# A change to a kernel

A Trainium2 kernel in raw Bass. Each change is traced through the code before it is run; then its result is given, and at the end why.

## The inputs

From the reference program:

~~~python
D_MODEL = 1024
BATCH = 1
SEQ = 1024
DEPTH = 1
DEC_BATCH = 8
DEC_SEQ = 16
PAST_LEN = 256
CHUNK = 64
QBLK = 128
H_A = 8
DH_A = 64
FOX_W = H_A * DH_A
H_B = 4
DK_B = 128
DV_B = 256
GLA_K = H_B * DK_B
GLA_V = H_B * DV_B
GLA_RANK = 16
GLA_TAU = 16
D_FF = 2816
CONV_W = 3
PLE_DIM = 256
LN_EPS = 1e-5
ALPHA = (2 * DEPTH) ** 0.25
BETA = (8 * DEPTH) ** -0.25
IN_SIZES = (FOX_W, FOX_W, FOX_W, H_A, GLA_K, GLA_K, GLA_V, GLA_V, GLA_RANK, D_MODEL, D_MODEL)
D_IN = FOX_W * 3 + H_A + GLA_K * 2 + GLA_V * 2 + GLA_RANK + D_MODEL * 2
kernel_name = "fox_gla_convffn_deepnorm_stream_step"
_drawn_inputs = setup_inputs
def setup_inputs(seed: int = 0) -> dict:
    key = jax.random.key(seed)
    ks = jax.random.split(key, 32)
    def nrm(k, shape, scale):
        return jax.random.normal(k, shape, jnp.float32) * scale
    D = D_MODEL
    return {
        "x_prompt": nrm(ks[0], (BATCH, SEQ, D), 1.0),
        "x_sample": nrm(ks[1], (DEC_BATCH, DEC_SEQ, D), 1.0),
        "cache_fox_k": nrm(ks[2], (DEPTH, DEC_BATCH, PAST_LEN, H_A, DH_A), 1.0),
        "cache_fox_v": nrm(ks[3], (DEPTH, DEC_BATCH, PAST_LEN, H_A, DH_A), 1.0),
        "cache_fox_logf": jax.nn.log_sigmoid(nrm(ks[4], (DEPTH, DEC_BATCH, PAST_LEN, H_A), 1.0) + 3.0),
        "state_gla": nrm(ks[5], (DEPTH, DEC_BATCH, H_B, DK_B, DV_B), 0.1),
        "cache_ffn_conv": nrm(ks[6], (DEPTH, DEC_BATCH, CONV_W - 1, 2 * D_FF), 1.0),
        "p_prompt": nrm(ks[7], (DEPTH, BATCH, SEQ, PLE_DIM), 1.0),
        "p_sample": nrm(ks[8], (DEPTH, DEC_BATCH, DEC_SEQ, PLE_DIM), 1.0),
        "w_in": nrm(ks[9], (DEPTH, D, D_IN), D ** -0.5),
        "b_fgate": jax.random.uniform(ks[10], (DEPTH, H_A), jnp.float32, 1.0, 4.0),
        "w_a2": nrm(ks[11], (DEPTH, GLA_RANK, GLA_K), GLA_RANK ** -0.5),
        "b_a2": nrm(ks[12], (DEPTH, GLA_K), 0.1),
        "g_gla": 1.0 + nrm(ks[13], (DEPTH, GLA_V), 0.05),
        "w_a_out": nrm(ks[14], (DEPTH, FOX_W, D), FOX_W ** -0.5),
        "w_b_out": nrm(ks[15], (DEPTH, GLA_V, D), GLA_V ** -0.5),
        "w_o": nrm(ks[16], (DEPTH, D, D), D ** -0.5 * BETA),
        "ln1_g": 1.0 + nrm(ks[17], (DEPTH, D), 0.05),
        "ln1_b": nrm(ks[18], (DEPTH, D), 0.02),
        "w_up": nrm(ks[19], (DEPTH, D, 2 * D_FF), D ** -0.5),
        "conv_w": nrm(ks[20], (DEPTH, CONV_W, 2 * D_FF), CONV_W ** -0.5),
        "conv_b": nrm(ks[21], (DEPTH, 2 * D_FF), 0.02),
        "w_down": nrm(ks[22], (DEPTH, D_FF, D), D_FF ** -0.5 * BETA),
        "ln2_g": 1.0 + nrm(ks[23], (DEPTH, D), 0.05),
        "ln2_b": nrm(ks[24], (DEPTH, D), 0.02),
        "w_pl": nrm(ks[25], (DEPTH, PLE_DIM, D), PLE_DIM ** -0.5 * BETA),
        "w_plg": nrm(ks[26], (DEPTH, D, D), D ** -0.5),
        "ln3_g": 1.0 + nrm(ks[27], (DEPTH, D), 0.05),
        "ln3_b": nrm(ks[28], (DEPTH, D), 0.02),
    }
def setup_inputs(seed=0):
    import zlib
    import numpy as np
    out = dict(_drawn_inputs(seed))
    spreads = {}
    factors = {'cache_fox_logf': 6.366,
     'state_gla': 3.613,
     'g_gla': 6.581,
     'ln1_b': 2.852,
     'conv_b': 6.448,
     'ln2_b': 2.945,
     'ln3_b': 2.741}
    for name, (base, spread) in spreads.items():
        noise = np.random.default_rng([zlib.crc32(name.encode()), seed]).standard_normal(out[name].shape)
        drawn = base * np.exp(spread * noise) if base else spread * noise
        out[name] = __import__('jax').numpy.asarray(drawn.astype(out[name].dtype))
    for name, factor in factors.items():
        out[name] = (out[name] * factor).astype(out[name].dtype)
    return out
~~~

## The kernel

This version passes the check below. Parts that the changes do not touch are left out, as marked.

~~~python
from contextlib import ExitStack
import numpy as np
# ... lines 3 to 8 stand in the diff
AX = mybir.AxisListType
P = 128
D = 1024
KT = D // P
SEQ, DEC_B, DEC_T = 1024, 8, 16
PAST = 256
T = SEQ + DEC_B * DEC_T
NP = SEQ // P
NT = T // P
THIRD = T // 3
H_A, DH = 8, 64
H_B, DK, DV = 4, 128, 256
RANK, TAU = 16, 16
D_FF, PLE = 2816, 256
NC_FF = D_FF // P
LN_EPS = 1e-5
ALPHA = 2.0 ** 0.25
NEG = -1e30
O_Q, O_K, O_V, O_F = 0, 512, 1024, 1536
# ... lines 28 to 35 stand in the diff
C_CAUSAL = C_LEV + 7 * P
C_NEG1 = C_CAUSAL + P
C_NHALF = C_NEG1 + 1
C_BM = C_NHALF + 1
C_ONE = C_BM + DEC_B
C_KEEP = C_ONE + 1
# ... lines 42 to 70 left out
def build(nc, x_prompt, x_sample, cache_fox_k, cache_fox_v, cache_fox_logf, state_gla, cache_ffn_conv,
          p_prompt, p_sample, w_in, b_fgate, w_a2, b_a2, g_gla, w_a_out, w_b_out, w_o, ln1_g, ln1_b,
          w_up, conv_w, conv_b, w_down, ln2_g, ln2_b, w_pl, w_plg, ln3_g, ln3_b, consts,
          y_p, y_s, fk_p, fv_p, fl_p, st_p, cv_p, fk_s, fv_s, fl_s, st_s, cv_s):
    ctx = ExitStack()
# ... lines 76 to 82 stand in the diff
            n = int(np.prod(dims))
            assert off + n <= M_ALL, (off, n)
            v = sb[0:parts, off:off + n]
            if len(dims) == 2:
                v = v.rearrange("p (a b) -> p a b", a=dims[0])
            if len(dims) == 3:
                v = v.rearrange("p (a b c) -> p a b c", a=dims[0], b=dims[1])
            return v
        off = {}
        def place(base, *items):
            for name, n in items:
                off[name] = base
                base += n
            return base
        e0 = place(0, ("keep", C_KEEP + 5), ("cw", 176), ("cacheT", 704), ("cols", 192), ("stat", 256))
        e0 = place(e0, ("ring", W_SLOTS * 1024), ("xT", 9216), ("oaT", 4608))
# ... lines 99 to 110 left out
        eb = place(e0, ("qb", 1152), ("kb", 1152), ("zb", 1152), ("b", 1152), ("qs", 1152), ("X", 2 * 1152),
                   ("ks", 1152), ("AT", 1152), ("vb", 2304), ("St", 768), ("S0", 2048), ("ktok", 1024),
                   ("ksm", 1024), ("qsm", 1152), ("on", 768), ("scan", 1152), ("a1T", 1152), ("wa2", 512),
# ... lines 114 to 129 stand in the diff
        causal = keep[:, C_CAUSAL:C_CAUSAL + P]
        neg1, nhalf, one = keep[:, C_NEG1:C_NEG1 + 1], keep[:, C_NHALF:C_NHALF + 1], keep[:, C_ONE:C_ONE + 1]
        bmask = keep[:, C_BM:C_BM + DEC_B]
# ... lines 133 to 139 left out
        xT = at(off["xT"], KT, T)
        ring = at(off["ring"], W_SLOTS, KT * P).rearrange("p s (k c) -> p s k c", k=KT)
        oaT = at(off["oaT"], 4, T)
# ... lines 143 to 154 left out
        cwT = at(off["cw"], 4, 44)
        cacheT = at(off["cacheT"], 44, 16)
# ... lines 157 to 174 left out
        AT = at(off["AT"], T)
# ... lines 176 to 182 left out
        wa1 = at(off["wa1"], KT, RANK)
        sq = at(off["sq"], 256)
        obT = at(off["obT"], 8, T)
# ... lines 186 to 201 stand in the diff
        def take(pe, key):
            n = len(turn)
            turn[key] = n
            if n >= 4:
                pe.wait_ge(free[n % 4], n // 4)
            return ps[:, n % 4, :]
        def filled(key):
            return full[turn[key] % 4]
        def drained(key):
            return free[turn[key] % 4]
        def count(key):
            return turn[key] // 4 + 1
        def product(eng, key):
            eng.wait_ge(filled(key), count(key))
            return ps[:, turn[key] % 4, :]
        def copied(eng, *keys):
            last = {}
            for k in keys:
                last[turn[k] % 4] = max(last.get(turn[k] % 4, 0), count(k))
            for s, v in last.items():
                eng.wait_ge(free[s], v)
        def past_pe(eng, *keys):
            last = {}
            for k in keys:
# ... lines 226 to 231 stand in the diff
        for j in range(4):
            chunks.append((("qa", j), *w_cols(w_in, O_Q + j * P)))
# ... lines 234 to 244 left out
        for j in range(KT):
            chunks.append((("ga", j), *w_cols(w_in, O_GA + j * P)))
            chunks.append((("gb", j), *w_cols(w_in, O_GB + j * P)))
            chunks.append((("ya", j), *w_cols(w_a_out, j * P, 4)))
            chunks.append((("yb", j), *w_cols(w_b_out, j * P)))
# ... lines 250 to 255 stand in the diff
        def weights(pe, name):
            n = w_index[name]
            pe.wait_ge(w_in_sem[n % W_SLOTS], 16 * (n // W_SLOTS + 1))
# ... lines 259 to 267 left out
        s_s0 = sem("state_in")
# ... lines 269 to 275 stand in the diff
        s_ok = [sem(f"k_stored{i}") for i in range(2)]
        s_ov = sem("v_stored")
# ... lines 278 to 284 stand in the diff
        s_pool = sem("pool_step")
# ... lines 286 to 307 left out
        s_mt = sem("merged_ready")
# ... lines 309 to 311 left out
        s_lrs = sem("ln_rstd_ready")
# ... lines 313 to 331 stand in the diff
            mm, tr = pe.matmul, pe.transpose
            def chain(out, pairs):
                for n, (l, r) in enumerate(pairs):
                    m = mm(out, l, r, start=(n == 0), stop=(n == len(pairs) - 1))
                return m
            def thirds(key, chunk, rhs, kt=KT, lhs=None):
                w = weights(pe, chunk) if lhs is None else lhs
                for g in range(3):
                    o = take(pe, (*key, g))
                    t = slice(g * THIRD, (g + 1) * THIRD)
                    m = chain(o[0:w.shape[-1], 0:THIRD], [(w[:, k, :], rhs[:, k, t]) for k in range(kt)])
                    m.then_inc(filled((*key, g)), 1)
                if chunk is not None:
                    w_last[chunk] = (*key, 2)
# ... lines 346 to 578 left out
            def turn_x1(n):
# ... lines 580 to 583 left out
                m.then_inc(filled(("x1T", n)), 1)
            pe.wait_ge(s_mt, 3 * KT)
            for n in range(NT):
# ... lines 587 to 590 left out
                m.then_inc(filled(("wo", n)), 1)
                if n >= 1:
# ... lines 593 to 604 stand in the diff
                for k in range(KT):
                    m = tr(o[:, k * P:(k + 1) * P], x1[:, n, k * P:(k + 1) * P], ident)
                m.then_inc(filled(("x2T", n)), 1)
                pe.wait_ge(s_pin[n % 2], 16 * (n // 2 + 1))
                o = take(pe, ("pT", n))
                for k in range(2):
                    m = tr(o[:, k * P:(k + 1) * P], pin[:, n % 2, k * P:(k + 1) * P], ident)
# ... lines 612 to 643 stand in the diff
                    embed_turn(n + 1)
                embed(n)
        @block.scalar
        def _(act):
            steps = [0]
            def link(ins):
                steps[0] += 1
                ins.then_inc(s_act, 1)
                act.wait_ge(s_act, steps[0])
            def copy(out, in_, scale=1.0):
                return act.activation(out, in_, ACT.Copy, scale=scale)
# ... lines 655 to 787 left out
            for j in range(KT):
                for g in range(3):
                    n = 3 * j + g
                    if n >= 2:
                        act.wait_ge(s_mt, n - 1)
                    for q, name in enumerate(("ga", "gb")):
                        o = product(act, (name, j, g))
# ... lines 795 to 837 stand in the diff
                    turn_in(n + 1)
                o = product(act, ("pg", n))
                if n >= 2:
                    copied(act, ("pp", n - 2))
                act.activation(sge[:, n % 2, :], o, ACT.Sigmoid).then_inc(drained(("pg", n)), 1)
        @block.vector
        def _(dve):
            steps = [0]
            def link(ins):
                steps[0] += 1
                ins.then_inc(s_dve, 1)
                dve.wait_ge(s_dve, steps[0])
            def stt(out, in0, scalar, in1, op0, op1):
                return dve.scalar_tensor_tensor(out=out, in0=in0, scalar=scalar, in1=in1, op0=op0, op1=op1)
            def rows(ap, n, w):
                return ap.rearrange("p (n w) -> p n w", w=w)[:, 0:n]
# ... lines 854 to 858 left out
            dve.tensor_copy(cwT, o[:, 0:176].rearrange("p (a c) -> p a c", a=4)).then_inc(drained("cwT"), 1)
# ... lines 860 to 886 left out
                dve.tensor_copy(kst[:, n % 2, :], o[:, 0:512]).then_inc(drained(("kt", n)), 1)
# ... lines 888 to 962 left out
            for h in range(H_B):
# ... lines 964 to 1048 left out
                for c in range(4):
                    o = product(dve, ("us", h, c))
                    for b in range(2):
                        v = S0[:, 2 * c + b, :]
                        ins = stt(v, v, dl[:, 8 + 2 * c + b:9 + 2 * c + b], o[:, b * DV:(b + 1) * DV], ALU.mult, ALU.add)
# ... lines 1054 to 1065 left out
            def stats(z):
                q = norms[0] % 4
                for c in range(2):
                    ins = dve.bn_stats(bnst[:, q, c * 6:(c + 1) * 6], z[:, c * 512:(c + 1) * 512])
# ... lines 1070 to 1072 left out
            def normed(z, out, gain, bias):
                q = (norms[0] - 1) % 4
                dve.wait_ge(s_lrs, norms[0])
# ... lines 1076 to 1081 stand in the diff
                o = product(dve, ("wo", n))
                z = x1[:, n, :]
                stt(z, xin[:, n % 2, :], ALPHA, o, ALU.mult, ALU.add).then_inc(drained(("wo", n)), 1)
# ... lines 1085 to 1134 stand in the diff
                    dve.wait_ge(s_oy[n % 3], 16 * (n // 3))
                z = z3[:, n % 3, :]
                dve.tensor_tensor(z, o, sge[:, n % 2, :], ALU.mult).then_inc(drained(("pp", n)), 1)
# ... lines 1138 to 1140 left out
                normed(z, z, g3, b3).then_inc(s_y, 1)
        @block.gpsimd
        def _(pool):
# ... lines 1144 to 1151 left out
            for n in range(NT):
                copied(pool, ("kt", n))
                dst = rows_p(fk_p)[n * P:(n + 1) * P, :] if n < NP else rows_s(fk_s)
# ... lines 1155 to 1194 left out
            for j in range(KT):
                for g in range(3):
                    n = 3 * j + g
                    copied(pool, ("ya", j, g), ("yb", j, g))
                    pool.tensor_tensor(mT[:, j, g * THIRD:(g + 1) * THIRD], sg[:, n % 2, 2, :], sg[:, n % 2, 3, :], ALU.add)\
                        .then_inc(s_mt, 1)
            norms = [0]
            def row_rstd():
                i = norms[0]
                q = i % 4
                norms[0] += 1
                pool.wait_ge(s_var, i + 1)
# ... lines 1207 to 1236 stand in the diff
                dst = y_p[0, n * P:(n + 1) * P, :] if n < NP else y_s.rearrange("b t d -> (b t) d")
# ... lines 1238 to 1245 stand in the diff
            pool.wait_ge(s_ol, 32)
        @block.sync
        def _(sp):
            def load(n):
                name, src, kt = chunks[n]
                if n >= W_SLOTS:
                    past_pe(sp, w_last[chunks[n - W_SLOTS][0]])
                sp.dma_start(ring[:, n % W_SLOTS, 0:kt, :], src).then_inc(w_in_sem[n % W_SLOTS], 16)
            def tokens(p_, s_, n):
                return p_[n * P:(n + 1) * P, :] if n < NP else s_.rearrange("b t d -> (b t) d")
            def bcast(v, dst, s):
                sp.dma_start(dst, v.partition_broadcast(P)).then_inc(s, 16)
            sp.dma_start(keep, consts[:, 0:C_KEEP]).then_inc(s_const, 16)
            for n in range(3):
                sp.dma_start(xs[:, n, :], tokens(x_prompt[0], x_sample, n)).then_inc(s_x[n % 3], 16)
            with nc.allow_non_contiguous_dma(reason="small columns"):
                sp.dma_start(bfg, b_fgate.rearrange("o h -> h o")).then_inc(s_small, 16)
                sp.dma_start(wf, w_in[0].rearrange("(k p) n -> p k n", p=P)[:, :, O_F:O_F + H_A]).then_inc(s_small, 16)
                sp.dma_start(cvst, cache_ffn_conv[0].rearrange("b r c -> (b r) c")).then_inc(s_cv, 16)
                sp.dma_start(cwst[:, 0:3, :], conv_w[0].rearrange("j (c p) -> c j p", p=P)).then_inc(s_cv, 16)
                sp.dma_start(cwst[:, 3, :], conv_b[0].rearrange("(c p) -> c p", p=P)).then_inc(s_cv, 16)
# ... lines 1267 to 1280 left out
            for b in range(DEC_B):
                if b >= 2:
                    past_pe(sp, ("spv", b - 2))
                for dst, src in ((kp, cache_fox_k), (vp, cache_fox_v)):
                    sp.dma_start(dst[:, b % 2, :].rearrange("p (n c) -> p n c", n=2),
                                 src[0, b].rearrange("(n p) h d -> p n (h d)", p=P)).then_inc(s_kv[b % 2], 16)
            copied(sp, ("soT", DEC_B - 1), ("soT", DEC_B - 2), ("spv", DEC_B - 1))
            sp.dma_start(wa2, w_a2[0]).then_inc(s_b, 16)
            with nc.allow_non_contiguous_dma(reason="16 columns"):
                sp.dma_start(wa1, w_in[0].rearrange("(k p) n -> p k n", p=P)[:, :, O_A1:O_A1 + RANK]).then_inc(s_b, 16)
            sp.dma_start(scanm, consts[:, C_SCAN:C_ALL]).then_inc(s_b, 16)
            first_up = w_index[("uv", 0)]
            for n in range(16, first_up + 4):
                load(n)
                if n == w_index[("yb", 1)]:
# ... lines 1296 to 1323 stand in the diff
_INS = ["x_prompt", "x_sample", "cache_fox_k", "cache_fox_v", "cache_fox_logf", "state_gla", "cache_ffn_conv",
# ... lines 1325 to 1346 left out
~~~

## The check

Each version is built for the chip and then run in the instruction-level simulator with its race detector on. The run must end, and the outputs must be finite and agree with the reference within bounds. A version can fail by a data race, a semaphore race, a deadlock, NaN or inf, wrong values, a read of memory that it has not written, or a refusal by the build. The simulator fills memory that was never written with NaN and refuses most reads of bytes that still belong to an earlier tile. The race detector takes semaphore waits and drains, with what follows from them, as order. Queue order serves between TensorE's matmuls and transposes, except in the row-tile case below; on another engine it does not order a compute instruction's write after an earlier compute instruction's read, whatever the distance. It also counts as data races, when nothing orders them, two engines on one PSUM bank and 32-partition quadrant, reads included; two matmuls from different row tiles of one tiling mode into one bank and quadrant; and two Pool instructions in which different Q7 cores both read or both write the same 16 partitions, the cores being counted from each operand's start partition. A wait on an engine's compute instruction covers its earlier compute instructions. Most reads of SBUF or PSUM bytes last written under another tensor's name are refused, padding included.

## Change 1, to the kernel above

~~~diff
--- before.py
+++ after.py
@@ -3,6 +3,7 @@
 import concourse.bass as bass
 from concourse import mybir
 F32 = mybir.dt.float32
+F32R = mybir.dt.float32r
 U32 = mybir.dt.uint32
 ALU = mybir.AluOpType
 ACT = mybir.ActivationFunctionType
@@ -28,8 +29,6 @@
 O_QB, O_KB, O_VB, O_RB = 1544, 2056, 2568, 3592
 O_A1, O_GA, O_GB = 4616, 4632, 5656
 HALVES = [64, 32, 16, 8, 4, 2, 1]
-FF_GROUPS = [8, 8, 6]
-GROUP_STARTS = [sum(FF_GROUPS[:g]) for g in range(len(FF_GROUPS) + 1)]
 W_SLOTS = 4
 C_ID = 0
 C_LEV = C_ID + P
@@ -76,7 +75,8 @@
     with ctx:
         def sem(name):
             return ctx.enter_context(nc.semaphore(name))
-        M_ALL = 52900
+        M_ALL = 53200
+        SB_BASE = (nc.sbuf_base + 31) // 32 * 32
         sb = ctx.enter_context(nc.sbuf_tensor("sb", [P, M_ALL], F32))
         ps = ctx.enter_context(nc.psum_tensor("ps", [P, 4, 1024], F32))
         def at(off, *dims, parts=P):
@@ -114,16 +114,29 @@
                    ("wa1", 128), ("sq", 256))
         assert eb <= off["obT"], (eb, off["obT"])
         place(e0, ("mT", 9216), ("wo", 8192), ("sg", 4 * 384 * 2))
-        off["x1T"], off["x1"] = off["xT"], off["obT"]
-        place(off["oaT"], ("xin", 2048), ("g1", 1024), ("b1", 1024))
-        place(e0, ("hT", 9216), ("wd", 8192), ("U", 4680))
-        assert off["U"] + 4680 <= off["x1"]
-        place(off["oaT"], ("y", 2340), ("cn", 72), ("cno", 512))
-        off["plg"] = off["x1T"]
-        place(off["U"], ("g2", 1024), ("b2", 1024), ("g3", 1024), ("b3", 1024))
-        place(off["oaT"], ("pl", 2048))
-        place(off["oaT"] + 3072, ("pin", 512), ("pT", 512))
-        place(off["hT"], ("x2T", 2048), ("sge", 2048), ("z3", 3072))
+        off["x1"] = off["obT"]
+        place(off["sg"], ("xin", 2048), ("g1", 1024), ("b1", 1024))
+        assert off["b1"] + 1024 <= off["x1"]
+        off["x1h"], off["x1l"] = off["xT"], off["mT"]
+        off["hh"], off["hl"] = off["oaT"], off["oaT"] + 2304
+        ee = place(off["wo"], ("ringh", 4096), ("wdr", 2048), ("wdh", 2048), ("U", 2344), ("y", 2344), ("cn", 72),
+                   ("cno", 256))
+        assert ee <= off["x1"]
+        off["plgr"], off["plgh"] = off["x1h"], off["x1l"]
+        off["plr"], off["plh"] = off["oaT"], off["oaT"] + 2048
+        place(off["wo"], ("g2", 1024), ("b2", 1024), ("g3", 1024), ("b3", 1024), ("x2h", 2048), ("x2l", 2048),
+              ("sge", 2048), ("z3", 3072))
+        place(off["ring"], ("pin", 512), ("pTh", 512), ("pTl", 512))
+        def named(name, base, *dims, kind=F32):
+            t = nc.alloc_sbuf_tensor_at(name, [P, int(np.prod(dims))], kind, offset=SB_BASE + 4 * base)
+            v = t[:, :]
+            if len(dims) == 2:
+                v = v.rearrange("p (a b) -> p a b", a=dims[0])
+            if len(dims) == 3:
+                v = v.rearrange("p (a b c) -> p a b c", a=dims[0], b=dims[1])
+            return v
+        def rounded(name, base, *dims):
+            return named(name, base, *dims, kind=F32R)
         keep = at(off["keep"], C_KEEP)
         ident = keep[:, C_ID:C_ID + P]
         levm = keep[:, C_LEV:C_LEV + 7 * P].bitcast(U32)
@@ -186,16 +199,25 @@
         mT = at(off["mT"], KT, T)
         wo = at(off["wo"], KT, D)
         sg = at(off["sg"], 2, 4, 384)
-        x1T, x1 = at(off["x1T"], KT, T), at(off["x1"], NT, D)
+        x1 = at(off["x1"], NT, D)
+        x1h, x1l = rounded("x1_hi", off["x1h"], KT, T), rounded("x1_lo", off["x1l"], KT, T)
         xin, g1, b1 = at(off["xin"], 2, D), at(off["g1"], D), at(off["b1"], D)
-        hT, wd = at(off["hT"], 8, T), at(off["wd"], 8, D)
-        U = at(off["U"], 2, 2, 1170)
-        y = at(off["y"], 2, 1170)
-        cn, cno = at(off["cn"], 2, 2, 18), at(off["cno"], 2, 256, parts=18)
-        plg, pl = at(off["plg"], KT, D), at(off["pl"], 2, D)
+        rawu = named("up_raw", off["ring"], 2, 2, KT * P).rearrange("p e v (k c) -> p e v k c", k=KT)
+        wuh = rounded("up_hi", off["ringh"], 2, 2, KT * P).rearrange("p e v (k c) -> p e v k c", k=KT)
+        wul = rounded("up_lo", off["ring"], 2, 2, KT * P).rearrange("p e v (k c) -> p e v k c", k=KT)
+        rawd = named("down_raw", off["wdr"], 2, D)
+        wdh, wdl = rounded("down_hi", off["wdh"], 2, D), rounded("down_lo", off["wdr"], 2, D)
+        hh, hl = rounded("h_hi", off["hh"], 2, T), rounded("h_lo", off["hl"], 2, T)
+        U, y = at(off["U"], 2, 1170), named("convolved_halves", off["y"], 2, 1170)
+        cn, cno = at(off["cn"], 2, 18), at(off["cno"], 256, parts=18)
+        rplg, rpl = named("plg_raw", off["plgr"], KT, D), named("pl_raw", off["plr"], 2, D)
+        plgh, plgl = rounded("plg_hi", off["plgh"], KT, D), rounded("plg_lo", off["plgr"], KT, D)
+        plh, pll = rounded("pl_hi", off["plh"], 2, D), rounded("pl_lo", off["plr"], 2, D)
         g2, b2, g3, b3 = (at(off[n], D) for n in ("g2", "b2", "g3", "b3"))
-        pin, pT = at(off["pin"], 2, PLE), at(off["pT"], 2, 2, P)
-        x2T, sge, z3 = at(off["x2T"], 2, KT, P), at(off["sge"], 2, D), at(off["z3"], 3, D)
+        pin = at(off["pin"], 2, PLE)
+        pTh, pTl = rounded("p_hi", off["pTh"], 2, 2, P), rounded("p_lo", off["pTl"], 2, 2, P)
+        x2h, x2l = rounded("x2_hi", off["x2h"], 2, KT, P), rounded("x2_lo", off["x2l"], 2, KT, P)
+        sge, z3 = at(off["sge"], 2, D), at(off["z3"], 3, D)
         full = [sem(f"psum_full{s}") for s in range(4)]
         free = [sem(f"psum_free{s}") for s in range(4)]
         turn = {}
@@ -226,6 +248,18 @@
                 last[turn[k] % 4] = max(last.get(turn[k] % 4, 0), count(k))
             for s, v in last.items():
                 eng.wait_ge(full[s], v)
+        bank = ps.rearrange("p s (a c) -> p (s a) c", a=2)
+        up_full = [sem(f"up_full{s}") for s in range(4)]
+        up_free = [sem(f"up_free{s}") for s in range(4)]
+        dn_full = [sem(f"down_full{s}") for s in range(3)]
+        dn_free = [sem(f"down_free{s}") for s in range(3)]
+        cn_full, cn_free = sem("new_columns_full"), sem("new_columns_free")
+        def up_use(j, d, v, g):
+            n = 6 * d + 3 * v + g
+            return n % 4, 3 * j + n // 4
+        def dn_use(j, d, w):
+            n = 18 * d + w
+            return n % 3, 12 * j + n // 3
         chunks = []
         def w_cols(w, c0, kt=KT):
             return w[0].rearrange("(k p) n -> p k n", p=P)[:, :, c0:c0 + P], kt
@@ -250,6 +284,7 @@
         for c in range(NC_FF):
             chunks.append((("uv", c), *w_cols(w_up, c * P)))
             chunks.append((("ug", c), *w_cols(w_up, D_FF + c * P)))
+        UP_ROUND = sum(1 for c in chunks if c[0][0] not in ("uv", "ug")) // W_SLOTS
         w_index = {c[0]: n for n, c in enumerate(chunks)}
         w_last = {}
         w_in_sem = [sem(f"weights_in{s}") for s in range(W_SLOTS)]
@@ -269,7 +304,6 @@
         s_wo = sem("wo_in")
         s_g1 = sem("ln1_in")
         s_xin = [sem(f"x_again_in{i}") for i in range(2)]
-        s_wd = sem("wdown_in")
         s_ple = sem("embedding_weights_in")
         s_pin = [sem(f"p_in{i}") for i in range(2)]
         s_o = sem("stores_done")
@@ -278,7 +312,7 @@
         s_ol = sem("logf_stored")
         s_cols = sem("gla_columns_in")
         s_ost = sem("state_stored")
-        s_ocn = [sem(f"conv_stored{i}") for i in range(2)]
+        s_ocn = sem("conv_stored")
         s_oy = [sem(f"y_stored{i}") for i in range(3)]
         s_dve = sem("dve_step")
         s_act = sem("act_step")
@@ -313,19 +347,30 @@
         s_x1 = sem("x1_ready")
         s_u0 = sem("U_cleared")
         s_up = sem("cache_columns_ready")
-        s_ygt = sem("conv_gate_ready")
+        s_conv = sem("convolved")
+        s_cv1 = sem("convolved_tap0")
+        s_cv2 = sem("convolved_tap1")
+        s_g2 = sem("ln23_in")
         s_gel = sem("gelu_ready")
-        s_cnr = sem("conv_new_ready")
-        s_hT = sem("h_ready")
+        s_cg = sem("U_read")
+        s_hm = sem("h_ready")
+        s_hh = sem("h_hi_ready")
+        s_hl = sem("h_lo_ready")
+        s_wh = sem("up_hi_ready")
+        s_wl = sem("up_lo_ready")
+        s_dh = sem("down_hi_ready")
+        s_dl = sem("down_lo_ready")
+        s_wdi = [sem(f"down_in{i}") for i in range(2)]
+        s_xh = sem("x1_hi_ready")
+        s_xa = sem("x1_scaled")
+        s_ph = sem("plg_hi_ready")
+        s_pl = sem("plg_lo_ready")
+        s_x2h = sem("x2_hi_ready")
         s_x2 = sem("x2_ready")
         s_y = sem("y_ready")
         block = ctx.enter_context(nc.Block())
-        def store_new(eng, c):
-            copied(eng, ("cn", c))
-            src = cno[:, c % 2, :].rearrange("r (v p) -> r v p", v=2)
-            for rows_, dst in (((0, 2), cv_p[0, 0]), ((2, 18), cv_s[0].rearrange("b r c -> (b r) c"))):
-                eng.dma_start(dst.rearrange("r (v c) -> r v c", v=2)[:, :, c * P:(c + 1) * P], src[rows_[0]:rows_[1]])\
-                    .then_inc(s_ocn[c % 2], 16)
+        def split3(hi_w, lo_w, hi_x, lo_x):
+            return [(hi_w, hi_x), (hi_w, lo_x), (lo_w, hi_x)]
         UNITS = [(h, i) for h in range(H_A) for i in reversed(range(NP))]
         @block.tensor
         def _(pe):
@@ -593,12 +638,51 @@
                     turn_x1(n - 1)
             turn_x1(NT - 1)
             copied(pe, *[("x1T", n) for n in range(NT)])
-            def turn_new(c):
-                pe.wait_ge(s_cnr, c + 1)
-                o = take(pe, ("cn", c))
+            pe.wait_ge(s_xh, NT)
+            copied(pe, *[("wo", n) for n in range(NT)])
+            def up(j, d):
                 for v in range(2):
-                    m = tr(o[0:18, v * P:(v + 1) * P], cn[:, c % 2, v, :], ident)
-                m.then_inc(filled(("cn", c)), 1)
+                    pe.wait_ge(s_wl, 4 * j + 2 * d + v + 1)
+                    for g in range(3):
+                        b, n = up_use(j, d, v, g)
+                        t = slice(g * THIRD, (g + 1) * THIRD)
+                        pe.wait_ge(up_free[b], n)
+                        pairs = []
+                        for k in range(KT):
+                            pairs += split3(wuh[:, d % 2, v, k, :], wul[:, d % 2, v, k, :], x1h[:, k, t], x1l[:, k, t])
+                        chain(bank[:, b, 0:THIRD], pairs).then_inc(up_full[b], 1)
+            def new_columns(j, d):
+                pe.wait_ge(s_cg, 4 * j + 2 * d + 4)
+                pe.wait_ge(cn_free, 2 * j + d)
+                for v in range(2):
+                    m = tr(bank[0:18, 7, v * P:(v + 1) * P], cn[:, v, :], ident)
+                m.then_inc(cn_full, 1)
+            def down(j, d):
+                pe.wait_ge(s_hl, 2 * j + d + 1)
+                pe.wait_ge(s_dl, 2 * j + d + 1)
+                for w in range(2 * NT):
+                    b, n = dn_use(j, d, w)
+                    t, c = slice(w // 2 * P, (w // 2 + 1) * P), slice(w % 2 * 512, (w % 2 + 1) * 512)
+                    pe.wait_ge(dn_free[b], n)
+                    e = d % 2
+                    chain(bank[:, 4 + b, :], split3(hh[:, e, t], hl[:, e, t], wdh[:, e, c], wdl[:, e, c]))\
+                        .then_inc(dn_full[b], 1)
+            up(0, 0)
+            with pe.Fori(0, NC_FF // 2 - 1) as j:
+                for d in (1, 2):
+                    up(j, d)
+                    new_columns(j, d - 1)
+                    down(j, d - 1)
+            up(0, NC_FF - 1)
+            new_columns(0, NC_FF - 2)
+            down(0, NC_FF - 2)
+            new_columns(0, NC_FF - 1)
+            down(0, NC_FF - 1)
+            for b in range(4):
+                pe.wait_ge(up_free[b], 6 * NC_FF // 4)
+            for b in range(3):
+                pe.wait_ge(dn_free[b], 6 * NC_FF)
+            pe.wait_ge(cn_free, NC_FF)
             def embed_turn(n):
                 pe.wait_ge(s_x2, n + 1)
                 o = take(pe, ("x2T", n))
@@ -612,32 +696,17 @@
                 m.then_inc(filled(("pT", n)), 1)
             def embed(n):
                 if n == 0:
-                    pe.wait_ge(s_ple, 16 * 6)
+                    pe.wait_ge(s_pl, KT + 2)
                 copied(pe, ("x2T", n), ("pT", n))
-                for name, w, a, kt in (("pg", plg, x2T, KT), ("pp", pl, pT, 2)):
+                for name, w, a, kt in (("pg", (plgh, plgl), (x2h, x2l), KT), ("pp", (plh, pll), (pTh, pTl), 2)):
                     o = take(pe, (name, n))
                     for c in range(2):
-                        m = chain(o[:, c * 512:(c + 1) * 512],
-                                  [(a[:, n % 2, k, :], w[:, k, c * 512:(c + 1) * 512]) for k in range(kt)])
+                        cc = slice(c * 512, (c + 1) * 512)
+                        pairs = []
+                        for k in range(kt):
+                            pairs += split3(a[0][:, n % 2, k, :], a[1][:, n % 2, k, :], w[0][:, k, cc], w[1][:, k, cc])
+                        m = chain(o[:, cc], pairs)
                     m.then_inc(filled((name, n)), 1)
-            c0 = 0
-            for grp, size in enumerate(FF_GROUPS):
-                for c in range(c0, c0 + size):
-                    thirds(("uv", c), ("uv", c), x1T)
-                    thirds(("ug", c), ("ug", c), x1T)
-                    if c > c0:
-                        turn_new(c - 1)
-                turn_new(c0 + size - 1)
-                pe.wait_ge(s_hT, c0 + size)
-                pe.wait_ge(s_wd, 16 * (grp + 1))
-                last = grp == len(FF_GROUPS) - 1
-                for n in range(NT):
-                    o = take(pe, ("dn", grp, n))
-                    for c in range(2):
-                        m = chain(o[:, c * 512:(c + 1) * 512],
-                                  [(hT[:, k, n * P:(n + 1) * P], wd[:, k, c * 512:(c + 1) * 512]) for k in range(size)])
-                    m.then_inc(filled(("dn", grp, n)), 1)
-                c0 += size
             embed_turn(0)
             for n in range(NT):
                 if n + 1 < NT:
@@ -795,43 +864,67 @@
                         act.activation(sg[:, n % 2, q, :], o[:, 0:THIRD], ACT.Sigmoid).then_inc(drained((name, j, g)), 1)
             for n in range(NT):
                 o = product(act, ("x1T", n))
-                copy(x1T[:, :, n * P:(n + 1) * P], o.rearrange("p (k t) -> p k t", k=KT)).then_inc(drained(("x1T", n)), 1)
-            def new_columns(c):
-                o = product(act, ("cn", c))
-                if c >= 2:
-                    act.wait_ge(s_ocn[c % 2], 32 * (c // 2))
-                copy(cno[:, c % 2, :], o[0:18, 0:256]).then_inc(drained(("cn", c)), 1)
-            act.wait_ge(s_u0, 1)
-            for c in range(NC_FF):
-                for v, name in enumerate(("uv", "ug")):
-                    if c >= 2:
-                        act.wait_ge(s_hT, c - 1)
-                        act.wait_ge(s_cnr, c - 1)
-                    u = U[:, c % 2, v, :]
+                copy(x1h[:, :, n * P:(n + 1) * P], o.rearrange("p (k t) -> p k t", k=KT)).then_inc(s_xh, 1)
+                copy(x1[:, n, :], x1[:, n, :], ALPHA).then_inc(s_xa, 1)
+            def up_hi(j, d, v):
+                act.wait_ge(w_in_sem[2 * (d % 2) + v], 16 * UP_ROUND + 16 * j + 16 * (d // 2 + 1))
+                copy(wuh[:, d % 2, v], rawu[:, d % 2, v]).then_inc(s_wh, 1)
+            def new_columns(j, d):
+                act.wait_ge(cn_full, 2 * j + d + 1)
+                act.wait_ge(s_ocn, 64 * j + 32 * d)
+                copy(cno, bank[0:18, 7, 0:256]).then_inc(cn_free, 1)
+            def halves(j, d, first=False, more=True):
+                for v in range(2):
+                    act.wait_ge(s_cg, 4 * j + 2 * d + v + 1)
+                    u = U[:, v, :]
                     for g in range(3):
-                        o = product(act, (name, c, g))
+                        b, n = up_use(j, d, v, g)
+                        act.wait_ge(up_full[b], n + 1)
                         if g < 2:
-                            copy(u[:, 2 + g * THIRD:2 + (g + 1) * THIRD], o[:, 0:THIRD]).then_inc(drained((name, c, g)), 1)
+                            copy(u[:, 2 + g * THIRD:2 + (g + 1) * THIRD], bank[:, b, 0:THIRD]).then_inc(up_free[b], 1)
                         else:
-                            link(copy(u[:, 2 + 2 * THIRD:2 + SEQ], o[:, 0:SEQ - 2 * THIRD]))
-                            copy(u[:, 2 + SEQ:2 + SEQ + 144].rearrange("p (b t) -> p b t", t=18)[:, :, 2:18],
-                                 o[:, SEQ - 2 * THIRD:THIRD].rearrange("p (b t) -> p b t", t=16)).then_inc(drained((name, c, g)), 1)
-                if c not in GROUP_STARTS:
-                    new_columns(c - 1)
-                act.wait_ge(s_ygt, c + 1)
+                            copy(u[:, 2 + 2 * THIRD:2 + SEQ], bank[:, b, 0:SEQ - 2 * THIRD])
+                            copy(u[:, 2 + SEQ:146 + SEQ].rearrange("p (b t) -> p b t", t=18)[:, :, 2:18],
+                                 bank[:, b, SEQ - 2 * THIRD:THIRD].rearrange("p (b t) -> p b t", t=16)).then_inc(up_free[b], 1)
+                    if more:
+                        up_hi(j, d + 1, v)
+                if not first:
+                    new_columns(j, d - 1)
+                act.wait_ge(s_wdi[d % 2], 16 * j + 16 * (d // 2 + 1))
+                copy(wdh[:, d % 2, :], rawd[:, d % 2, :]).then_inc(s_dh, 1)
+                act.wait_ge(s_conv, 4 * j + 2 * d + 2)
                 act.activation(y[:, 1, 0:1168], y[:, 1, 0:1168], ACT.Gelu_apprx_tanh).then_inc(s_gel, 1)
-                if c + 1 in GROUP_STARTS:
-                    new_columns(c)
-            past_pe(act, ("dn", 2, NT - 1), ("dn", 2, NT - 2), ("dn", 2, NT - 3))
+                act.wait_ge(s_hm, 2 * j + d + 1)
+                copy(hh[:, d % 2, 0:SEQ], y[:, 0, 0:SEQ])
+                copy(hh[:, d % 2, SEQ:T].rearrange("p (b t) -> p b t", t=DEC_T),
+                     y[:, 0, SEQ + 2:SEQ + 146].rearrange("p (b t) -> p b t", t=18)[:, :, 0:DEC_T]).then_inc(s_hh, 1)
+            past_pe(act, ("wo", NT - 1))
+            for v in range(2):
+                up_hi(0, 0, v)
+            halves(0, 0, first=True)
+            with act.Fori(0, NC_FF // 2 - 1) as j:
+                for d in (1, 2):
+                    halves(j, d)
+            halves(0, NC_FF - 1, more=False)
+            new_columns(0, NC_FF - 1)
+            def ple_hi(k, w, h):
+                act.wait_ge(s_ple, 32)
+                copy(h[:, k, :], w[:, k, :]).then_inc(s_ph, 1)
+            for b in range(4):
+                act.wait_ge(up_full[b], 6 * NC_FF // 4)
+            for k in range(KT):
+                ple_hi(k, rplg, plgh)
+            for k in range(2):
+                ple_hi(k, rpl, plh)
             def turn_in(n):
                 o = product(act, ("x2T", n))
                 if n >= 2:
                     past_pe(act, ("pg", n - 2))
-                copy(x2T[:, n % 2], o.rearrange("p (k t) -> p k t", k=KT)).then_inc(drained(("x2T", n)), 1)
+                copy(x2h[:, n % 2], o.rearrange("p (k t) -> p k t", k=KT)).then_inc(s_x2h, 1)
                 o = product(act, ("pT", n))
                 if n >= 2:
                     past_pe(act, ("pp", n - 2))
-                copy(pT[:, n % 2], o[:, 0:256].rearrange("p (k t) -> p k t", k=2)).then_inc(drained(("pT", n)), 1)
+                copy(pTh[:, n % 2], o[:, 0:256].rearrange("p (k t) -> p k t", k=2)).then_inc(s_x2h, 1)
             turn_in(0)
             for n in range(NT):
                 if n + 1 < NT:
@@ -1076,6 +1169,12 @@
                 link(dve.tensor_scalar(z, z, mv[:, q, 0:1], lrs[:, q:q + 1], ALU.subtract, ALU.mult))
                 link(dve.tensor_tensor(z, z, gain, ALU.mult))
                 return dve.tensor_tensor(out, z, bias, ALU.add)
+            def x1_lo(n):
+                dve.wait_ge(s_xh, n + 1)
+                o = product(dve, ("x1T", n))
+                t = slice(n * P, (n + 1) * P)
+                dve.tensor_tensor(x1l[:, :, t], o.rearrange("p (k t) -> p k t", k=KT), x1h[:, :, t].bitcast(F32),
+                                  ALU.subtract).then_inc(drained(("x1T", n)), 1)
             dve.wait_ge(s_g1, 32)
             for n in range(NT):
                 dve.wait_ge(s_xin[n % 2], 16 * (n // 2 + 1))
@@ -1085,50 +1184,92 @@
                 copied(dve, ("wo", n))
                 stats(z)
                 normed(z, z, g1, b1).then_inc(s_x1, 1)
-            for c in range(NC_FF):
-                for v, name in enumerate(("uv", "ug")):
-                    copied(dve, *[(name, c, g) for g in range(3)])
-                    dve.wait_ge(s_up, 2 * c + v + 1)
-                    if c == 0:
-                        past_pe(dve, ("x1T", NT - 1))
-                    if c:
-                        dve.wait_ge(s_hT, c)
-                    u = U[:, c % 2, v, :]
-                    cc = v * NC_FF + c
-                    w = [cwT[:, a, cc:cc + 1] for a in range(4)]
-                    yv = y[:, v, 0:1168]
-                    link(dve.tensor_scalar(yv, u[:, 0:1168], w[0], w[3], ALU.mult, ALU.add))
-                    link(stt(yv, u[:, 1:1169], w[1], yv, ALU.mult, ALU.add))
-                    ins = stt(yv, u[:, 2:1170], w[2], yv, ALU.mult, ALU.add)
-                    if v == 0:
-                        link(ins)
-                    else:
-                        ins.then_inc(s_ygt, 1)
-                grp = [g for g in range(3) if sum(FF_GROUPS[:g]) <= c][-1]
-                k = c - sum(FF_GROUPS[:grp])
-                if k == 0 and grp:
-                    past_pe(dve, ("dn", grp - 1, NT - 1))
-                dve.wait_ge(s_gel, c + 1)
-                dve.tensor_tensor(hT[:, k, 0:SEQ], y[:, 0, 0:SEQ], y[:, 1, 0:SEQ], ALU.mult)
-                ya, yb = (rows(y[:, v, SEQ + 2:SEQ + 146], DEC_B, 18)[:, :, 0:DEC_T] for v in range(2))
-                dve.tensor_tensor(rows(hT[:, k, SEQ:T], DEC_B, DEC_T), ya, yb, ALU.mult).then_inc(s_hT, 1)
-                if k == FF_GROUPS[grp] - 1:
+                if n:
+                    x1_lo(n - 1)
+            x1_lo(NT - 1)
+            def up_lo(j, d, v):
+                dve.wait_ge(s_wh, 4 * j + 2 * d + v + 1)
+                dve.tensor_tensor(wul[:, d % 2, v], rawu[:, d % 2, v], wuh[:, d % 2, v].bitcast(F32), ALU.subtract)\
+                    .then_inc(s_wl, 1)
+            def halves(j, d, first=False, more=True):
+                c = 2 * j + d
+                if not first:
+                    dve.wait_ge(s_hl, c)
+                for v in range(2):
+                    for g in range(3):
+                        b, n = up_use(j, d, v, g)
+                        dve.wait_ge(up_free[b], n + 1)
+                    dve.wait_ge(s_up, 4 * j + 2 * d + v + 1)
+                    u, yv = U[:, v, :], y[:, v, 0:1168]
+                    w = [cwT[:, a, bass.ds(c + v * NC_FF, 1)] for a in range(4)]
+                    dve.tensor_scalar(yv, u[:, 0:1168], w[0], w[3], ALU.mult, ALU.add).then_inc(s_cv1, 1)
+                    dve.wait_ge(s_cv1, 4 * j + 2 * d + v + 1)
+                    stt(yv, u[:, 1:1169], w[1], yv, ALU.mult, ALU.add).then_inc(s_cv2, 1)
+                    dve.wait_ge(s_cv2, 4 * j + 2 * d + v + 1)
+                    stt(yv, u[:, 2:1170], w[2], yv, ALU.mult, ALU.add).then_inc(s_conv, 1)
+                    if more:
+                        up_lo(j, d + 1, v)
+                dve.wait_ge(s_dh, 2 * j + d + 1)
+                dve.tensor_tensor(wdl[:, d % 2, :], rawd[:, d % 2, :], wdh[:, d % 2, :].bitcast(F32), ALU.subtract)\
+                    .then_inc(s_dl, 1)
+                dve.wait_ge(s_gel, 2 * j + d + 1)
+                dve.tensor_tensor(y[:, 0, 0:1168], y[:, 0, 0:1168], y[:, 1, 0:1168], ALU.mult).then_inc(s_hm, 1)
+                dve.wait_ge(s_hh, 2 * j + d + 1)
+                e = d % 2
+                dve.tensor_tensor(hl[:, e, 0:SEQ], y[:, 0, 0:SEQ], hh[:, e, 0:SEQ].bitcast(F32), ALU.subtract)
+                dve.tensor_tensor(rows(hl[:, e, SEQ:T], DEC_B, DEC_T), rows(y[:, 0, SEQ + 2:SEQ + 146], DEC_B, 18)[:, :, 0:DEC_T],
+                                  rows(hh[:, e, SEQ:T].bitcast(F32), DEC_B, DEC_T), ALU.subtract).then_inc(s_hl, 1)
+            def add_down(j, d, n):
+                for w in (2 * n, 2 * n + 1):
+                    b, m = dn_use(j, d, w)
+                    dve.wait_ge(dn_full[b], m + 1)
+                    z = x1[:, n, (w % 2) * 512:(w % 2 + 1) * 512]
+                    dve.tensor_tensor(z, z, bank[:, 4 + b, :], ALU.add).then_inc(dn_free[b], 1)
+            dve.wait_ge(s_xa, NT)
+            for v in range(2):
+                up_lo(0, 0, v)
+            halves(0, 0, first=True)
+            with dve.Fori(0, NC_FF // 2 - 1) as j:
+                for d in (1, 2):
+                    halves(j, d)
                     for n in range(NT):
-                        o = product(dve, ("dn", grp, n))
-                        z = x1[:, n, :]
-                        stt(z, z, ALPHA if grp == 0 else 1.0, o, ALU.mult, ALU.add).then_inc(drained(("dn", grp, n)), 1)
-            dve.wait_ge(s_ple, 16 * 6)
+                        add_down(j, d - 1, n)
+            halves(0, NC_FF - 1, more=False)
+            for n in range(NT):
+                add_down(0, NC_FF - 2, n)
+            def ple_lo(k, i, w, h, l):
+                dve.wait_ge(s_ph, i + 1)
+                dve.tensor_tensor(l[:, k, :], w[:, k, :], h[:, k, :].bitcast(F32), ALU.subtract).then_inc(s_pl, 1)
             def second(n):
-                copied(dve, ("dn", 2, n))
                 z = x1[:, n, :]
                 stats(z)
                 normed(z, z, g2, b2).then_inc(s_x2, 1)
-                dve.wait_ge(s_x2, n + 1)
-            past_pe(dve, ("dn", 2, NT - 1))
+            def turn_lo(n):
+                dve.wait_ge(s_x2h, 2 * n + 2)
+                o = product(dve, ("x2T", n))
+                dve.tensor_tensor(x2l[:, n % 2], o.rearrange("p (k t) -> p k t", k=KT), x2h[:, n % 2].bitcast(F32),
+                                  ALU.subtract).then_inc(drained(("x2T", n)), 1)
+                o = product(dve, ("pT", n))
+                dve.tensor_tensor(pTl[:, n % 2], o[:, 0:256].rearrange("p (k t) -> p k t", k=2), pTh[:, n % 2].bitcast(F32),
+                                  ALU.subtract).then_inc(drained(("pT", n)), 1)
+            for n in range(NT):
+                add_down(0, NC_FF - 1, n)
+            dve.wait_ge(s_g2, 64)
+            for b in range(3):
+                dve.wait_ge(dn_free[b], 6 * NC_FF)
             second(0)
-            for n in range(NT):
+            for k in range(KT):
+                ple_lo(k, k, rplg, plgh, plgl)
+            for k in range(2):
+                ple_lo(k, KT + k, rpl, plh, pll)
+            second(1)
+            turn_lo(0)
+            dve.wait_ge(s_ocn, 32 * NC_FF)
+            for n in range(NT):
+                if n + 2 < NT:
+                    second(n + 2)
                 if n + 1 < NT:
-                    second(n + 1)
+                    turn_lo(n + 1)
                 copied(dve, ("pg", n))
                 o = product(dve, ("pp", n))
                 if n >= 3:
@@ -1207,30 +1348,47 @@
                 pool.tensor_scalar(lve[:, q:q + 1], mv[:, q, 1:2], LN_EPS, None, ALU.add).then_inc(s_lve, 1)
                 pool.wait_ge(s_lve, i + 1)
                 pool.tensor_tensor(lrs[:, q:q + 1], lve[:, q:q + 1], nhalf, ALU.pow).then_inc(s_lrs, 1)
-            pool.wait_ge(s_mt, 3 * KT)
-            pool.memset(U[:, :, :, 0:2], 0.0).then_inc(s_u0, 1)
             for n in range(NT):
                 row_rstd()
-            for c in range(NC_FF):
-                if c >= 2:
-                    pool.wait_ge(s_hT, c - 1)
-                    past_pe(pool, ("cn", c - 2))
-                for v in range(2):
-                    u = U[:, c % 2, v, SEQ + 2:SEQ + 146].rearrange("p (b t) -> p b t", t=18)
-                    pool.tensor_copy(u[:, :, 0:2], cacheT[:, v * NC_FF + c, :].rearrange("p (b r) -> p b r", r=2)).then_inc(s_up, 1)
-                for v in range(2):
-                    u = U[:, c % 2, v, :]
-                    copied(pool, *[(("uv", "ug")[v], c, g) for g in range(3)])
-                    pool.tensor_copy(cn[:, c % 2, v, 0:2], u[:, SEQ:SEQ + 2])
-                    ins = pool.tensor_copy(cn[:, c % 2, v, 2:18].rearrange("p (b r) -> p b r", r=2),
-                                           u[:, SEQ + 2:SEQ + 146].rearrange("p (b t) -> p b t", t=18)[:, :, 16:18])
-                ins.then_inc(s_cnr, 1)
-                if c:
-                    store_new(pool, c - 1)
-            store_new(pool, NC_FF - 1)
+            past_pe(pool, ("wo", NT - 1))
+            pool.wait_ge(s_x1, NT)
+            pool.memset(U[:, :, 0:2], 0.0).then_inc(s_cg, 2)
+            def cached(j, d, v):
+                pool.wait_ge(s_cg, 4 * j + 2 * d + v + 1)
+                u = U[:, v, SEQ + 2:SEQ + 146].rearrange("p (b t) -> p b t", t=18)
+                src = cacheT.rearrange("p c (b r) -> p c b r", r=2)[:, bass.ds(2 * j + d + v * NC_FF, 1), :, :]
+                pool.tensor_copy(u[:, :, 0:2], src.rearrange("p a b r -> p (a b) r")).then_inc(s_up, 1)
+            def gather(j, d, v):
+                if v == 0:
+                    pool.wait_ge(cn_free, 2 * j + d)
+                pool.wait_ge(s_conv, 4 * j + 2 * d + v + 1)
+                u = U[:, v, :]
+                pool.tensor_tensor(cn[:, v, 0:2], u[:, SEQ:SEQ + 2], one.to_broadcast([P, 2]), ALU.mult)
+                pool.tensor_copy(cn[:, v, 2:18].rearrange("p (b r) -> p b r", r=2),
+                                 u[:, SEQ + 2:SEQ + 146].rearrange("p (b t) -> p b t", t=18)[:, :, 16:18]).then_inc(s_cg, 1)
+            def store_new(j, d):
+                pool.wait_ge(cn_free, 2 * j + d + 1)
+                src = cno.rearrange("r (v p) -> r v p", v=2)
+                for r0, r1, dst in ((0, 2, cv_p[0, 0]), (2, 18, cv_s[0].rearrange("b r c -> (b r) c"))):
+                    pool.dma_start(dst.rearrange("r (v c) -> r v c", v=2)[:, :, bass.ds((2 * j + d) * P, P)], src[r0:r1])\
+                        .then_inc(s_ocn, 16)
+            def columns(j, d, store=True):
+                cached(j, d, 0)
+                cached(j, d, 1)
+                if store:
+                    store_new(j, d - 1)
+                gather(j, d, 0)
+                gather(j, d, 1)
+            columns(0, 0, store=False)
+            with pool.Fori(0, NC_FF // 2 - 1) as j:
+                for d in (1, 2):
+                    columns(j, d)
+            columns(0, NC_FF - 1)
+            store_new(0, NC_FF - 1)
             row_rstd()
-            for n in range(NT):
-                if n + 1 < NT:
+            row_rstd()
+            for n in range(NT):
+                if n + 2 < NT:
                     row_rstd()
                 row_rstd()
                 pool.wait_ge(s_y, n + 1)
@@ -1238,8 +1396,8 @@
                 pool.dma_start(dst, z3[:, n % 3, :]).then_inc(s_oy[n % 3], 16)
             for i in range(3):
                 pool.wait_ge(s_oy[i], 16 * 3)
+            pool.wait_ge(s_ocn, 32 * NC_FF)
             for i in range(2):
-                pool.wait_ge(s_ocn[i], 32 * NC_FF // 2)
                 pool.wait_ge(s_ok[i], 16 * (5 - i))
             pool.wait_ge(s_ost, 32 * H_B)
             pool.wait_ge(s_ov, 32)
@@ -1296,28 +1454,45 @@
                     sp.wait_ge(s_ost, 32 * H_B)
                     past_pe(sp, ("us", 3, 3))
                     sp.dma_start(wo, w_o[0].rearrange("(k p) n -> p k n", p=P)).then_inc(s_wo, 16)
+            sp.wait_ge(s_mt, 3 * KT)
             bcast(ln1_g[0], g1, s_g1)
             bcast(ln1_b[0], b1, s_g1)
             for n in range(NT):
                 if n >= 2:
                     copied(sp, ("wo", n - 2))
                 sp.dma_start(xin[:, n % 2, :], tokens(x_prompt[0], x_sample, n)).then_inc(s_xin[n % 2], 16)
-            c0 = 0
-            for grp, size in enumerate(FF_GROUPS):
-                past_pe(sp, ("wo", NT - 1) if grp == 0 else ("dn", grp - 1, NT - 1))
-                sp.dma_start(wd[:, 0:size, :], w_down[0].rearrange("(k p) n -> p k n", p=P)[:, c0:c0 + size, :]).then_inc(s_wd, 16)
-                for n in range(first_up + 2 * c0 + 4, min(first_up + 2 * (c0 + size) + 4, len(chunks))):
-                    load(n)
-                c0 += size
+            def load_up(j, d):
+                for v in range(2):
+                    b, n = up_use(j, d - 2, v, 2)
+                    sp.wait_ge(up_full[b], n + 1)
+                    sp.dma_start(rawu[:, d % 2, v], w_up[0].rearrange("(k p) n -> p k n", p=P)
+                                 [:, :, bass.ds((2 * j + d) * P + v * D_FF, P)]).then_inc(w_in_sem[2 * (d % 2) + v], 16)
+            def load_down(j, d, wait=True):
+                if wait:
+                    b, n = dn_use(j, d - 2, 2 * NT - 1)
+                    sp.wait_ge(dn_full[b], n + 1)
+                sp.dma_start(rawd[:, d % 2, :], w_down[0, bass.ds((2 * j + d) * P, P), :]).then_inc(s_wdi[d % 2], 16)
+            past_pe(sp, ("wo", NT - 1))
+            load_down(0, 0, wait=False)
+            load_down(0, 1, wait=False)
+            load_up(0, 2)
+            with sp.Fori(0, NC_FF // 2 - 2) as j:
+                for d in (1, 2):
+                    load_up(j, d + 2)
+                    load_down(j, d + 1)
+            load_up(0, NC_FF - 1)
+            load_down(0, NC_FF - 2)
+            load_down(0, NC_FF - 1)
+            for b in range(4):
+                sp.wait_ge(up_full[b], 6 * NC_FF // 4)
             for n in range(2):
                 sp.dma_start(pin[:, n, :], tokens(p_prompt[0, 0], p_sample[0], n)).then_inc(s_pin[n], 16)
-            past_pe(sp, ("ug", NC_FF - 1, 2))
-            sp.dma_start(plg, w_plg[0].rearrange("(k p) n -> p k n", p=P)).then_inc(s_ple, 16)
-            sp.wait_ge(s_hT, NC_FF)
-            sp.wait_ge(s_cnr, NC_FF)
-            sp.dma_start(pl, w_pl[0].rearrange("(k p) n -> p k n", p=P)).then_inc(s_ple, 16)
             for v, dst in ((ln2_g, g2), (ln2_b, b2), (ln3_g, g3), (ln3_b, b3)):
-                bcast(v[0], dst, s_ple)
+                bcast(v[0], dst, s_g2)
+            sp.dma_start(rplg, w_plg[0].rearrange("(k p) n -> p k n", p=P)).then_inc(s_ple, 16)
+            for b in range(3):
+                sp.wait_ge(dn_full[b], 6 * NC_FF)
+            sp.dma_start(rpl, w_pl[0].rearrange("(k p) n -> p k n", p=P)).then_inc(s_ple, 16)
             for n in range(2, NT):
                 past_pe(sp, ("pT", n - 2))
                 sp.dma_start(pin[:, n % 2, :], tokens(p_prompt[0, 0], p_sample[0], n)).then_inc(s_pin[n % 2], 16)
~~~

### Trace

1. Hunks in order.
 - F32R added; FF_GROUPS and GROUP_STARTS removed.
 - M_ALL 52900 to 53200; SB_BASE added.
 - Placement: xin/g1/b1 on sg, x1h on xT, x1l on mT, hh/hl on oaT, ringh/wdr/wdh/U/y/cn/cno from wo. `named` and `rounded` make separate tensors at absolute addresses over sb.
 - Views: rawu "up_raw" and wul "up_lo" on ring, wuh "up_hi" on ringh; raw/hi/lo for down, plg, pl; hi/lo for p, x2, h, x1.
 - PSUM: `bank`, with up_full/up_free (banks 0-3), dn_full/dn_free (banks 4-6), cn_full/cn_free (bank 7).
 - UP_ROUND; semaphores s_wd, s_ygt, s_cnr, s_hT removed, about twenty added; s_ocn becomes one.
 - PE: up, new_columns, down in a Fori; three-term products in embed.
 - ACT: x1h copy, x1 scaling, up_hi, halves, ple_hi, turn_in.
 - DVE: x1_lo, up_lo, halves, add_down, ple_lo, turn_lo.
 - Pool: cached, gather, store_new, columns; row_rstd order.
 - SP: s_mt wait, load_up, load_down in a Fori, embedding loads.

2. Addresses in words. C_KEEP = 1163, so keep takes 1168. cw ends at 1344, cacheT 2048, cols 2240, stat 2496. ring is 2496..6592, xT ..15808, oaT ..20416 = e0. mT is 20416..29632, wo ..37824, sg ..40896. xin, g1, b1 end at 41920. ringh is 29632..33728, wdr ..35776, wdh ..37824, U ..40168, y ..42512, cn ..42584, cno ..42840. The base of obT is in left-out lines; the assertion `ee <= off["x1"]` guards it.

3. Does sb fit? 53200 * 4 = 212800 bytes. The Trainium skill's SBUF page gives about 208 KiB usable, 212992 bytes. That leaves 192 bytes for whatever precedes sb; the value of nc.sbuf_base is not printed. A refusal is possible but nothing printed shows one.

4. The x1 stage. SP waits `s_mt, 3 * KT` before writing g1/b1/xin over sg, so Pool's reads of sg are past. For n = 0, DVE fills x1[0] and incs s_x1. PE's x1T turn fills a slot, ACT copies to x1h and incs s_xh, and DVE's x1_lo waits `s_xh, n + 1`, subtracts and drains the slot. ACT and DVE do not meet on the PSUM bank, as DVE follows s_xh. x1l tokens n-1 lie on mT tokens n-1, read only by wo(n-1), whose completion DVE had waited. ACT scales x1[n] after x1T n is filled, so PE has read it; DVE later waits `s_xa, NT`. No race here. x1_hi is read as x1h or its bitcast, the same name.

5. PSUM use by up. up_use(0,0,0,0) is bank 0, use 0; (0,0,1,1) is n=4, bank 0, use 1. (0,1,0,0) is n=6, bank 2, use 1. A Fori trip consumes 12 uses, 3 per bank, matching `3 * j`. In all 132/4 = 33 = 6*22//4. Down: 18 per chunk, 6 per bank, 12 per trip, total 132 = 6*22. Both close. The last chunk is d = 21 with j = 0: up_use gives n from 126 to 131, uses 31 and 32, right. Banks 0-3 overlay old slots 0 and 1: PE has `copied` for x1T and wo before up. Banks 4-6 and 7 are slots 2 and 3, under the same wait.

6. Chunk semaphores. s_cg starts at 2 after the memset; cached(0,0,0) wants 1, cached(0,0,1) wants 2. gather(0,0,v) raises it to 3 and 4; new_columns(0,0) on PE wants 4. cached(0,1,1) wants 4. ACT halves(0,1) for v=0 wants 3. gather waits s_conv v+1, and s_conv comes from DVE after up_free and s_up. cn_full waits c+1 and cno waits s_ocn 32*c: at c = 1 it wants 32, from store_new(0,0), issued in columns(0,1) before its gathers. At c=0 Pool stores after cn_free 1, and ACT's halves(0,1) makes new_columns(0,0) after PE's. PE's order is up(0,1), new_columns(0,0), so up(0,1) needs only drains which ACT gives earlier in halves(0,1). No cycle appears.

7. y reuse. DVE's halves(c) waits `s_hl, c`, and s_hl follows s_hh, so ACT's reads are past. Gelu waits `s_conv, 4j+2d+2`. The product and hl subtract are separated by s_hm and s_hh. These close.

8. Who writes the raw bytes, and under which name? rawd: load_down writes `rawd`, "down_raw", for d = 0 and 1 with wait=False. So up_hi's sibling for down reads its own name. rplg and rpl likewise are loaded under their own names.

9. The same question for rawu. ACT's first reads are `up_hi(0, 0, v)`: it waits `w_in_sem[2 * (d % 2) + v], 16 * UP_ROUND + 16 * j + 16 * (d // 2 + 1)`, that is round UP_ROUND + 1, then `copy(wuh[:, d % 2, v], rawu[:, d % 2, v])`. SP's load_up begins at `load_up(0, 2)`. Chunks 0 and 1 are therefore not written by load_up.

10. They come from `for n in range(16, first_up + 4): load(n)`, which the diff leaves. load does `sp.dma_start(ring[:, n % W_SLOTS, 0:kt, :], src)`, and ring is `at(off["ring"], ...)`, a view of tensor "sb". Slots 0 to 3 hold uv0, ug0, uv1, ug1. rawu is `named("up_raw", off["ring"], ...)`, another tensor at the same bytes. The values are right and the semaphore orders them, but the bytes were last written under "sb" and are read under "up_raw". The check refuses such a read. Could an earlier write under "up_raw" exist? load_up(0, 2) waits up_full of use (0,0,v,2), which needs PE up(0,0), which needs s_wl, which needs s_wh from this very copy. So none can precede it.

11. In-place raw to lo: wul is written over rawu by DVE element by element after ACT's s_wh; later load_up rewrites as "up_raw" after PE's up_full. From chunk 2 on the names agree. The two first chunks are the only mismatch. DVE's up_lo(0,0,v) would read rawu in the same state.

12. Remaining places. pin, z3, sge, g2 are written under "sb" before being read. g2/b2 overlay ringh after up_full 33 on all banks. plg raw over x1h likewise waits up_full; ple_lo writes over its own raw. pl raw waits dn_full 132, after the last read of hh. cno is read by PE nowhere; Pool DMA reads it, and ACT waits s_ocn. Nothing earlier than step 10 was found.

13. Forecast: the ordering and counts hold. The first read of up_raw by ACT should be refused as a read of bytes belonging to sb, certain on every schedule. The tight space of step 3 is only a possibility ahead of it.

Verdict before the run: it reads memory that it has not written, or goes out of bounds (chance of passing: 10 in 100).

### Result

The version read memory that it had not written, or went out of bounds.

~~~text
RuntimeError: Attempt to read data for sbuf tensor up_raw_51 (id: 9) accessed memory that's potentially conflicting with
  - sb (line 80, 
~~~

## Trying a fix

Step 10 found it: the refused tensor `up_raw` is `rawu`, read by ACT's `up_hi(0, 0, v)`, and the conflicting `sb` is `ring`, through which `load` fills chunks 0 and 1. Those four loads must write through `rawu`, as `load_up` already does.

~~~diff
--- before.py
+++ after.py
@@ -1409,5 +1409,7 @@
                 if n >= W_SLOTS:
                     past_pe(sp, w_last[chunks[n - W_SLOTS][0]])
-                sp.dma_start(ring[:, n % W_SLOTS, 0:kt, :], src).then_inc(w_in_sem[n % W_SLOTS], 16)
+                s = n % W_SLOTS
+                dst = rawu[:, s // 2, s % 2] if name[0] in ("uv", "ug") else ring[:, s, 0:kt, :]
+                sp.dma_start(dst, src).then_inc(w_in_sem[s], 16)
             def tokens(p_, s_, n):
                 return p_[n * P:(n + 1) * P, :] if n < NP else s_.rearrange("b t d -> (b t) d")
~~~

The four up loads keep their bytes, waits and increments, and slot s equals 2 * d + v in `rawu`, so ACT and DVE read bytes written as `up_raw`. The mapping needs `first_up` to be a multiple of four, which `UP_ROUND` already assumes. Counts and space are unchanged. The first read stopped the run before the new loops, so a later race, name clash or rounding fault could still show. Chance of passing: 76 in 100.

The patched version passed the check.

The run confirms the patch and, through the counted waits, the slot mapping, which rested on left-out chunk lines; it was not run on a chip. The patch only quiets the check: bytes, waits and increments are the same, and nothing is given up. "Those four loads must write through `rawu`" is too strong: ACT's `up_hi` and DVE's `up_lo` could instead read chunks 0 and 1 through `ring`. By the printed code a third place is the definition of `rawu`: made with `at(off["ring"], 2, 2, KT * P)` in place of `named`, it would be a view of `sb`, and every load and read of the raw up weights would use that one name. Neither of these two was run.

## Why change 1 failed

The rule comes from the check: most reads of bytes last written under another tensor's name are refused. Before the change both the load and the matmuls went through `ring`, so one name covered both.

A chip has no tensor names, and the copy waits on `w_in_sem` for the full DMA increment, which the Trainium skill's DMA page says means the data has landed. Only the checker objects.

The trace in hindsight. Right outcome by the right cause, decided by steps 9 and 10. One statement in step 6 is false: `up(0, 1)` does not need only drains, since `up` also waits on `s_wl`; DVE's `up_lo` gives that in its `halves(0, 0)`, so the absence of a cycle stands. Recounted: `ring` at words 2496 to 6592, `ee` at 42840, 33 uses per up bank, 132 per down bank, 192 bytes between 212800 and 212992. Step 3's open space doubt is settled: the program was built and simulated, and the patched version has the same `M_ALL`. Step 2 rested on the left-out base of `obT`, guarded by its assertion, which the build passed. Steps 4 to 8, 11 and 12 named no other fault, and the pass of the patched version agrees with that.

To carry over. When a change lays a new named tensor over bytes that an old view still fills, list every writer of those bytes, the prefetch left unchanged by the diff included, and check that the first read uses the name of the last write.
